# A change to a kernel

A Trainium2 kernel in Tile. Each change is traced through the code before it is run; then its result is given, and at the end why.

## The inputs

From the reference program:

~~~python
D_MODEL = 1024
BATCH = 1
SEQ = 256
DEPTH = 2
CTX_LEN = 256
GRID_W = 64
ATTN_HEADS = 8
ATTN_KV_HEADS = 2
HEAD_DIM = 64
WINDOW = 128
WBLOCK = 128
ROPE_THETA = 10000.0
HG_HEADS = 4
HG_DK = 128
HG_DV = 128
HG_CHUNK = 64
N_EXPERTS = 16
EXPERT_FF = 1024
CAPACITY_FACTOR = 2
N_MOD = 6
LN_EPS = 1e-6
DEEPNORM_ALPHA = (2 * DEPTH) ** 0.25
DEEPNORM_BETA = (8 * DEPTH) ** -0.25
ATTN_Q_DIM = ATTN_HEADS * HEAD_DIM
ATTN_KV_DIM = ATTN_KV_HEADS * HEAD_DIM
HG_K_DIM = HG_HEADS * HG_DK
HG_V_DIM = HG_HEADS * HG_DV
IN_SIZES = (ATTN_Q_DIM, ATTN_KV_DIM, ATTN_KV_DIM, HG_K_DIM, HG_K_DIM, HG_K_DIM, HG_V_DIM, HG_V_DIM, D_MODEL, D_MODEL)
IN_DIM = sum(IN_SIZES)
kernel_name = 'hybrid_swa_hgrn2_ecmoe_diffusion_block'
_drawn_inputs = setup_inputs
def setup_inputs(seed: int = 0) -> dict:
    key = jax.random.key(seed)
    ks = jax.random.split(key, 24)
    f32 = jnp.float32
    def nrm(k, shape, scale):
        return jax.random.normal(k, shape, f32) * scale
    D = D_MODEL
    return {
        'x': nrm(ks[0], (BATCH, SEQ, D), 1.0),
        'c': nrm(ks[1], (BATCH, D), 1.0),
        'ctx': nrm(ks[2], (BATCH, CTX_LEN, D), 1.0),
        'c_ctx': nrm(ks[3], (D,), 1.0),
        'w_mod': nrm(ks[4], (DEPTH, D, N_MOD * D), D ** -0.5),
        'b_mod': nrm(ks[5], (DEPTH, N_MOD * D), 0.02),
        'w_in': nrm(ks[6], (DEPTH, D, IN_DIM), D ** -0.5),
        'attn_sink': nrm(ks[7], (DEPTH, ATTN_HEADS), 1.0),
        'hgrn_lb_fw': nrm(ks[8], (DEPTH, HG_K_DIM), 0.5),
        'hgrn_lb_bw': nrm(ks[9], (DEPTH, HG_K_DIM), 0.5),
        'hgrn_norm_g': 1.0 + nrm(ks[10], (DEPTH, HG_V_DIM), 0.02),
        'w_branch_attn': nrm(ks[11], (DEPTH, ATTN_Q_DIM, D), DEEPNORM_BETA * ATTN_Q_DIM ** -0.5),
        'w_branch_hgrn': nrm(ks[12], (DEPTH, HG_V_DIM, D), DEEPNORM_BETA * HG_V_DIM ** -0.5),
        'w_out': nrm(ks[13], (DEPTH, D, D), DEEPNORM_BETA * D ** -0.5),
        'w_router': nrm(ks[14], (DEPTH, D, N_EXPERTS), D ** -0.5),
        'w_gate': nrm(ks[15], (DEPTH, N_EXPERTS, D, EXPERT_FF), D ** -0.5),
        'w_up': nrm(ks[16], (DEPTH, N_EXPERTS, D, EXPERT_FF), D ** -0.5),
        'w_down': nrm(ks[17], (DEPTH, N_EXPERTS, EXPERT_FF, D), DEEPNORM_BETA * EXPERT_FF ** -0.5),
        'ln_g': 1.0 + nrm(ks[18], (DEPTH, 2, D), 0.02),
        'ln_b': nrm(ks[19], (DEPTH, 2, D), 0.02),
    }
def setup_inputs(seed=0):
    import zlib
    import numpy as np
    out = dict(_drawn_inputs(seed))
    spreads = {}
    factors = {'ctx': 10.899,
     'b_mod': 4.84,
     'attn_sink': 48.417,
     'hgrn_lb_fw': 22.03,
     'hgrn_lb_bw': 8.0,
     'hgrn_norm_g': 34.956}
    for name, (base, spread) in spreads.items():
        noise = np.random.default_rng([zlib.crc32(name.encode()), seed]).standard_normal(out[name].shape)
        drawn = base * np.exp(spread * noise) if base else spread * noise
        out[name] = jnp.asarray(drawn.astype(out[name].dtype))
    for name, factor in factors.items():
        out[name] = (out[name] * factor).astype(out[name].dtype)
    return out
~~~

## The kernel

This version passes the check below. Parts that the changes do not touch are left out, as marked.

~~~python
import itertools
import math
from contextlib import ExitStack
import numpy as np
import concourse.bass as bass
import concourse.tile as tile
from concourse import mybir
from concourse._compat import with_exitstack
F32 = mybir.dt.float32
F32R = mybir.dt.float32r
I32 = mybir.dt.int32
AF = mybir.ActivationFunctionType
ALU = mybir.AluOpType
AX = mybir.AxisListType
PSUM = bass.MemoryType.PSUM
D = 1024
KT = D // 128
DEPTH = 2
HEADS = 8
DH = 64
NE = 16
CAP = 32
FF = 1024
HH = 4
IN_DIM = 5376
EPS = 1e-6
ALPHA = (2 * DEPTH) ** 0.25
O_QA, O_KA, O_VA, O_QH, O_ZF, O_ZB, O_IH, O_GH, O_GA, O_GB = (
    0, 512, 640, 768, 1280, 1792, 2304, 2816, 3328, 4352)
C_ID, C_ROT, C_COS, C_SIN, C_WM, C_TRI, C_ONE, C_IOTA, C_SEL, C_SUM, C_END = (
    0, 128, 256, 512, 768, 1024, 1152, 1280, 1312, 1408, 1424)
NEG = -1.0e30
PRI = 100
CH = 150
SPOTS = 24
LATE = (8, 4)
BURST = (1, 5)
WMP = 12
AHEAD = (2, 7)
EARLY = ((7,),(7,))
def _shape_tables():
    cst = np.zeros((128, C_END), np.float32)
    cst[:, C_ID:C_ID + 128] = np.eye(128)
    rot = np.zeros((128, 128), np.float32)
    for m in range(128):
        if m % 32 < 16:
            rot[m + 16, m] = -1.0
        else:
            rot[m - 16, m] = 1.0
    cst[:, C_ROT:C_ROT + 128] = rot
    t = np.arange(256)
    inv = (np.float32(10000.0) ** (-np.arange(16, dtype=np.float32) / np.float32(16))).astype(np.float32)
    for p in range(128):
        d = p % 64
        pos = (t // 64 if d < 32 else t % 64).astype(np.float32)
        ang = (pos * inv[d % 16]).astype(np.float32)
        cst[p, C_COS:C_COS + 256] = np.cos(ang)
        cst[p, C_SIN:C_SIN + 256] = np.sin(ang)
    p, j = np.arange(128)[:, None], np.arange(128)[None, :]
    cst[:, C_WM:C_WM + 128] = np.where(j <= p, 0.0, NEG)
    cst[:, C_WM + 128:C_WM + 256] = np.where(j >= p, 0.0, NEG)
    cst[:, C_TRI:C_TRI + 128] = (p < j)
    cst[:, C_ONE:C_ONE + 128] = 1.0
    cst[:, C_IOTA:C_IOTA + 32] = np.arange(1, 33)[None, :]
    msk = np.zeros((128, 6, 32), np.int32)
    s, u = (np.arange(128) % 32)[:, None], np.arange(32)[None, :]
    for i, m in enumerate((0, 1, 2, 4, 8, 16)):
        if m == 0:
            msk[:, i] = (s == u)
        else:
            msk[:, i] = ((s // (2 * m)) == (u // (2 * m))) & ((s // m) % 2 != (u // m) % 2)
    for j in range(3):
        cst[:, C_SEL + 32 * j:C_SEL + 32 * j + 32] = (np.arange(32) % 2 == j - 1) if j else 1.0
    for e in range(NE):
        cst[np.arange(128) % 32 == e, C_SUM + e] = 1.0
    return cst, msk.reshape(128, 6 * 32)
def _dram(t, offset, pattern):
    return bass.AP(tensor=t.tensor, offset=t.offset + offset, ap=pattern)
def _view(t, offset, pattern):
    return bass.AP(tensor=t.tensor, offset=t.offset + offset, ap=[list(t.ap[0])] + pattern)
def pairs(v, k):
    return v[:, 256 * (k // 2) + k % 2:256 * (k // 2) + 256:2]
class HL:
    def __init__(self, hi, lo):
        self.hi, self.lo = hi, lo
    def __getitem__(self, k):
        return HL(self.hi[k], self.lo[k])
@with_exitstack
def tile_kernel(ctx, tc, x, c, ctx_in, c_ctx, w_mod, b_mod, w_in, attn_sink, lb_fw, lb_bw, norm_g,
# ... lines 90 to 92 left out
    def pool(stack, name, bufs=1, **kw):
        return stack.enter_context(tc.tile_pool(name=name, bufs=bufs, reuse_waits="tile", **kw))
    P = pool(ctx, "P")
    T = pool(ctx, "T")
    PS = ctx.enter_context(tc.tile_pool(name="PS", bufs=1, space=PSUM))
    def ps(tag, bufs):
        return PS.tile([128, 512], F32, name=tag, tag=tag, bufs=bufs)
    def acc():
        return ps("acc", 2)
    def tr():
        return ps("tr", 1)
    def hsb():
        return ps("hs", 1)
    def ob():
        return ps("o", 1)
    def mdb():
        return ps("md", 1)
    turn = [0]
    def tr3():
        turn[0] += 1
        return (tr, hsb, mdb)[turn[0] % 3]()
    def scb():
        return ps("sc", 2)
    def t2(name, tag="t2", bufs=2):
        return T.tile([128, 512], F32, name=name, tag=tag, bufs=bufs)
    def te(name):
        return t2(name, "te", 2)
    def tp(name):
        return t2(name, "tp", 1)
    def in_order(chain, ins):
        if chain:
            tc.add_manual_dep(ins.ins, chain[0].ins.name,
                              mybir.DependencyInfo(mybir.DependencyClass.NoSync, mybir.DependencyReason.DATA),
                              reason="order")
        chain[:] = [ins]
    def mm3(p, a, b, start, stop, **kw):
        mm(p, a.hi, b.hi, start=start, stop=False, **kw)
        mm(p, a.hi, b.lo, start=False, stop=False, **kw)
        mm(p, a.lo, b.hi, start=False, stop=stop, **kw)
    first = []
# ... lines 133 to 135 left out
    cst = P.tile([128, C_END], F32, name="cst")
    in_order(first, nc.sync.dma_start(cst[:, :128], cst_d[:, :128]))
    ident = cst[:, C_ID:C_ID + 128]
    nhalf = P.tile([128, 8], F32, name="nhalf")
    nc.gpsimd.memset(nhalf, -0.5)
    neg = P.tile([128, 1], F32, name="neg")
# ... lines 142 to 144 left out
    ccol = P.tile([128, 16], F32, name="ccol")
    nc.vector.tensor_copy(ccol, pt[:, :16])
    scol = P.tile([128, KT, 32], F32, name="scol")
    nc.gpsimd.memset(scol, 0.0)
    sg = P.tile([128, 16], F32, name="sg")
# ... lines 150 to 152 left out
    msk = P.tile([128, 6, 32], I32, name="msk")
    nc.gpsimd.dma_start(msk.rearrange("p b c -> p (b c)"), msk_d)
    sink = P.tile([128, DEPTH, HEADS], F32, name="sink")
# ... lines 156 to 161 left out
    cols = P.tile([128, 24], F32, name="cols")
    nc.vector.tensor_copy(cols, pt[:, :24])
    ng = cols[:, 16:24]
    lbc = P.tile([128, 2, HH], F32, name="lbc")
    olb = P.tile([128, 2, HH], F32, name="olb")
    lt = P.tile([128, 4, 2, HH], F32, name="lt")
# ... lines 168 to 179 left out
    MT = {l: P.tile([128, 12, 4, 2], F32, name=f"modT{l}") for l in range(DEPTH)}
    BM = P.tile([128, DEPTH, 12, 4], F32, name="bmod")
# ... lines 182 to 194 left out
    def mod_cols(l, pm, a, q0, dq, ns):
        nc.vector.tensor_copy(a, pm[:, 0:256])
        pt = mdb()
        for m in range(2):
            nc.tensor.transpose(pt[:, 128 * m:128 * m + 128], pairs(a, m) if q0 in (6, 8) else a[:, 128 * m:128 * m + 128], ident)
        pv = pt[:, 0:256].rearrange("p (m q j r) -> p q j m r", m=2, q=2, j=2)
        for s in range(ns):
            for q in range(2):
                nc.vector.tensor_tensor(MT[l][:, q0 + dq * q, :, s].rearrange("p (j m) -> p j m", j=2), pv[:, q, :, :, s],
                                        BM[:, l, q0 + dq * q].rearrange("p (j m) -> p j m", j=2), op=ALU.add)
    def mod_first(M0, g):
        pm = mdb()
        for k in range(0, KT, 2):
            w = M0.tile([128, 2, 2, 256], F32, name="wmod", bufs=8)
            for a in range(2):
                in_order(first, nc.sync.dma_start(w[:, :, a], _dram(w_mod, k * 128 * 6 * D + a * D + 256 * g,
                                                                    [[6 * D, 128], [128 * 6 * D, 2], [1, 256]])))
            for kk in range(2):
                for j in range(4):
                    mm(pm[32 * j:32 * j + 32, 0:128], scol[:, k + kk, :], w[:, kk, j // 2, 128 * (j % 2):128 * (j % 2) + 128],
                       start=(k + kk == 0), stop=(k + kk == KT - 1))
        a = t2("row")[:, 0:128]
        nc.vector.tensor_copy(a, pm[:, 0:128])
        pt = mdb()
        nc.tensor.transpose(pt[:, 0:128], a, ident)
        pv = pt[:, 0:128].rearrange("p (q b r) -> p q b r", q=2, b=2)
        m = 2 * (g % 2)
        for s in range(2):
            nc.vector.tensor_tensor(MT[0][:, g // 2:4:2, m:m + 2, s], pv[:, :, :, s], BM[:, 0, g // 2:4:2, m:m + 2], op=ALU.add)
    def mod_steps(l, q0, ns):
        state = {}
        def load(k, md):
            w = md.tile([128, 1024], F32, name="wmod", tag="wmod", bufs=2)
            ins = nc.sync.dma_start(w, _dram(w_mod, l * D * 6 * D + k * 128 * 6 * D + 512 * q0, [[6 * D, 128], [1, 1024]]))
            if first:
                in_order(first[:], ins)
            state[k] = w
        def work(k, md):
            if k == 0:
                state["p"] = mdb()
            pm, w = state["p"], state.pop(k)
            for j in range(4):
                mm(pm[32 * j:32 * j + 32, 0:256], scol[:, k, :], w[:, 256 * j:256 * j + 256],
                   start=(k == 0), stop=(k == KT - 1))
            if k < KT - 1:
                return
            mod_cols(l, pm, md.tile([128, 256], F32, name="mrow", tag="mrow", bufs=1), q0, 1, ns)
        return [(lambda md, k=k: load(k, md), lambda md, k=k: work(k, md)) for k in range(KT)]
    def mcol(l, sec, k, s):
        return MT[l][:, 2 * sec + k // 4, k % 4, s:s + 1]
    def bcast_rows(l, sec, dst, S, after=()):
        for s in range(S):
            for h in range(2):
                p = tr3()
                for m in range(4):
                    ins = nc.tensor.transpose(p[:, 128 * m:128 * m + 128],
                                              MT[l][:, 2 * sec + h, m, s:s + 1].to_broadcast([128, 128]), ident)
                    if after:
                        in_order(list(after), ins)
                nc.scalar.copy(dst[:, s, 512 * h:512 * h + 512], p)
    pows = []
    def ln_stats(src, n, seq=None):
        st = T.tile([128, 2, 6], F32, name="st", tag="st" + n, bufs=2)
        mv = T.tile([128, 3], F32, name="mv", tag="mv" + n, bufs=3)
        for h in range(2):
            ins = nc.vector.bn_stats(st[:, h], src[:, 512 * h:512 * h + 512])
            if seq is not None:
                in_order(seq, ins)
        return ln_scale(st, mv, seq)
    def ln_scale(st, mv, seq=None):
        ins = nc.vector.bn_aggr(mv[:, 0:2], st)
        if seq is not None:
            in_order(seq, ins)
        ins = nc.vector.tensor_scalar(mv[:, 2:3], mv[:, 1:2], EPS, None, op0=ALU.add)
        if seq is not None:
            in_order(seq, ins)
        pows.append(nc.gpsimd.tensor_tensor(mv[:, 2:3], mv[:, 2:3], nhalf[:, 0:1], op=ALU.pow))
        return mv[:, 0:1], mv[:, 2:3]
    def ln_plain(dst, src, act=False, both=False, seq=None):
        mu, r = ln_stats(src, "p", seq)
        if both:
            nc.vector.tensor_scalar(dst[:, 0:512], src[:, 0:512], mu, r, op0=ALU.subtract, op1=ALU.mult)
            dst, src = dst[:, 512:], src[:, 512:]
        if act:
            m = T.tile([128, 1], F32, name="mr", tag="mr", bufs=2)
            nc.gpsimd.tensor_tensor(m, mu, r, op=ALU.mult)
            pows.append(nc.gpsimd.tensor_tensor(m, m, neg, op=ALU.mult))
            nc.scalar.activation(dst, src, AF.Identity, bias=m, scale=r)
        else:
            nc.vector.tensor_scalar(dst, src, mu, r, op0=ALU.subtract, op1=ALU.mult)
    def ln_params(l, i, dst, after=None):
        for d, src in zip(dst, (ln_g, ln_b)):
            if after:
                in_order(after, nc.sync.dma_start(d, _dram(src, (2 * l + i) * D, [[0, 128], [1, D]])))
            else:
                nc.gpsimd.dma_start(d, _dram(src, (2 * l + i) * D, [[0, 128], [1, D]]))
    def ln_affine(dst, src, lnp, share=False):
        mu, r = ln_stats(src, "a")
        nc.vector.scalar_tensor_tensor(dst, src, mu, lnp[0], op0=ALU.subtract, op1=ALU.mult)
        if share:
            nc.scalar.mul(dst, dst, r)
            nc.gpsimd.tensor_add(dst, dst, lnp[1])
        else:
            nc.vector.scalar_tensor_tensor(dst, dst, r, lnp[1], op0=ALU.mult, op1=ALU.add)
    def transposed(xh, s, k, sink_fn, p):
        for j in range(2):
            for i in range(2):
                nc.tensor.transpose(p[:, 256 * j + 128 * i:256 * j + 128 * i + 128],
                                    xh(2 * s + i)[:, 128 * (k + j):128 * (k + j) + 128], ident)
        for j in range(2):
            sink_fn(k + j, p[:, 256 * j:256 * j + 256], j)
    def modulate(eng, o, i, l, sec_sh, sec_sc, k, s):
        if eng:
            nc.vector.tensor_scalar(o, i, mcol(l, sec_sc, k, s), mcol(l, sec_sh, k, s), op0=ALU.mult, op1=ALU.add)
        else:
            nc.scalar.activation(o, i, AF.Identity, bias=mcol(l, sec_sh, k, s), scale=mcol(l, sec_sc, k, s))
    def to_uT(l, uT, xh, streams, banks=None, ks=range(0, KT, 2)):
        for k in ks:
            for s in streams:
                u = te("u")
                def sink_fn(kk, p, j):
                    modulate(j, u[:, 256 * j:256 * j + 256], p, l, 0, 1, kk, s)
                transposed(xh, s, k, sink_fn, banks[(k // 2 + 2 * s) % 4]() if banks else (tr, hsb, scb, scb, ob, acc)[(k + s) % 6]())
                d = uT[:, k:k + 2, 256 * s:256 * s + 256]
                uv = u.rearrange("p (a b) -> p a b", a=2)
                cast[:] = [nc.scalar.copy(d.hi, uv)]
                sub = nc.vector.tensor_sub(d.lo, uv, d.hi)
        return sub
    XX = []
    ready = []
    cast = []
    sX, sZ = ExitStack(), ExitStack()
    def new_X():
        for i, v in enumerate((x, ctx_in)):
            XP = pool(sX if i else ctx, f"X{i}", side="right")
            xt = XP.tile([128, 2, D], F32, name=f"X{i}")
            nc.gpsimd.dma_start(xt, _dram(v, 0, [[D, 128], [128 * D, 2], [1, D]]))
            XX.extend(xt[:, j, :] for j in range(2))
        return XX
    def xh_first(s0):
        L = pool(s0, "L0")
        xh0 = L.tile([128, 4, D], F32, name="xh0")
        for t in range(4):
            xi = L.tile([128, D], F32, name="xi", bufs=4)
            nc.scalar.dma_start(xi, (x if t < 2 else ctx_in)[0, 128 * (t % 2):128 * (t % 2) + 128, :])
            ln_plain(xh0[:, t, :], xi)
        return lambda t: xh0[:, t, :]
    def front(l, fillers, X=None, finish=None):
        last = l == DEPTH - 1
        S = 1 if last else 2
        NT = 2 * S
        TQ = 128 * NT
        wbase = l * D * IN_DIM
        st = ExitStack()
        HLp = pool(st, f"HL{l}")
        RW = pool(st, f"RW{l}")
        WM = pool(st, f"WM{l}")
        sU, sC = ExitStack(), ExitStack()
        def raw(name):
            return RW.tile([128, 2048], F32, name=name, tag="raw", bufs=3 if last else 2)
# ... lines 355 to 360 left out
        def filler(f):
            if f:
                f[0](WM)
                behind.append(f[1])
            if len(behind) > 0 or not f and behind:
                behind.pop(0)(WM)
        def fill():
            todo[0] += 1
            for _ in range(BURST[1] if last and todo[0] == BURST[0] else 0):
                filler(fillers.pop(0))
                todo[1] += 1
            while fillers and todo[1] * SPOTS < (todo[0] - 2) * nfill:
                filler(fillers.pop(0))
                todo[1] += 1
        H = pool(st, f"H{l}")
        U = pool(sU, f"U{l}")
        attnT = H.tile([128, 4, TQ], F32, name="attnT", tag="attnT")
        hgT = H.tile([128, 4, TQ], F32, name="hgT")
        qT = H.tile([128, 4, TQ], F32, name="qT", tag="qT")
        uT = HL(*(U.tile([128, KT, 512], F32R, name="uT" + n) for n in "hl"))
        def split(w, k, Z=None, busy=None, held=None):
            n = w.shape[1]
            hi = (Z or HLp).tile([128, 2048], F32R, name="wh", tag="wh", bufs=2)[:, :n]
            lo = (Z or HLp).tile([128, 2048], F32R, name="wl", tag="wl", bufs=2)[:, :n]
            for i in range(2):
                r = slice(n // 2 * i, n // 2 * i + n // 2)
                ins = nc.scalar.copy(hi[:, r], w[:, r])
                if held:
                    in_order([held], ins)
            busy = busy or ((nc.vector, None), (nc.gpsimd, None))
            n //= len(busy)
            for i, (eng, after) in enumerate(busy):
                r = slice(n * i, n * i + n)
                ins = eng.tensor_sub(lo[:, r], w[:, r], hi[:, r])
                if after:
                    in_order([after], ins)
            return HL(*(v.rearrange("p (k n) -> p k n", k=k) for v in (hi, lo)))
        def cols_tile(*segs, busy=None, held=None):
            fill()
            w = raw("win")
            wv = w.rearrange("p (k n) -> p k n", k=KT)
            o = 0
            for off, n in segs:
                ins = nc.sync.dma_start(wv[:, :, o:o + n], _dram(w_in, wbase + off, [[IN_DIM, 128], [128 * IN_DIM, KT], [1, n]]))
                in_order(first if l == 0 and not chained else first[:], ins)
                o += n
            return split(w, KT, None, busy, held)
        def fm(w, j, n, p=None, ks=range(KT)):
            p = acc() if p is None else p
            for k in ks:
                mm3(p[:, :n], w[:, k, 128 * j:128 * j + 128], uT[:, k, 0:n], k == 0, k == KT - 1)
            return p
        def hg_q(h, w, j, p=None):
            p = p or fm(w, j, TQ)
            q = C.tile([128, TQ], F32, name="qraw", bufs=2)
            sgt = t2("sgt")
            nc.scalar.activation(sgt[:, :TQ], p[:, :TQ], AF.Sigmoid)
            nc.vector.tensor_mul(q, p[:, :TQ], sgt[:, :TQ])
            return q
        def hg_z(h, d, w, j, K, F, p=None):
            p = p or fm(w, j, 512)
            nc.scalar.activation(F[:, d], p, AF.Sigmoid)
            nc.scalar.activation(K[:, d], p, AF.Sigmoid, scale=-1.0)
            if l > 0:
                dd = 1 - d
                nc.vector.tensor_scalar(F[:, d], F[:, d], olb[:, dd, h:h + 1], lbc[:, dd, h:h + 1],
                                        op0=ALU.mult, op1=ALU.add)
                nc.vector.tensor_scalar(K[:, d], K[:, d], olb[:, dd, h:h + 1], None, op0=ALU.mult)
        def hg_chain(h, q, K, F):
            Q = C.tile([128, 2, TQ], F32, name="Q")
            Dg = C.tile([128, NT, 32], F32, name="Dg")
            AT = C.tile([128, NT, 128], F32, name="AT", bufs=2)
            A1 = C.tile([128, S, 2, 128], F32, name="A1")
            A2 = C.tile([128, 2, 256], F32, name="A2")
            def mask(i):
                return msk[:, i, None, :].to_broadcast([128, NT, 32])
            def sums(Pr, sel, p, start, stop):
                pr = Pr.rearrange("p (t b u) -> p b t u", b=4, u=32)
                for b in range(4):
                    mm(p[32 * b:32 * b + 32, 0:32 * NT].rearrange("p (t u) -> p t u", u=32),
                       cst[:, C_SEL + 32 * sel:C_SEL + 32 * sel + 32], pr[:, b], start=start, stop=stop)
            def take(i, p):
                pv = p[:, :32 * NT].rearrange("p (t u) -> p t u", u=32)
                if i == 0:
                    nc.vector.tensor_tensor(Dg, pv, mask(0), op=ALU.mult)
                else:
                    nc.vector.copy_predicated(Dg, mask(i), pv)
# ... lines 448 to 455 left out
            def update(m):
                f, nf = Fm[0], 512 // m
                if m < 128:
# ... lines 459 to 463 left out
                    fn = C.tile([128, 2, nf // 2], F32, name=f"F{2 * m}")
# ... lines 465 to 485 left out
            for i, m in ((3, 4), (4, 8), (5, 16)):
                KM = tp("KM")[:, :TQ]
# ... lines 488 to 540 left out
        def hg_out(h, A, ihv):
# ... lines 542 to 552 left out
            hg = C.tile([128, TQ], F32, name="hg")
            nc.scalar.activation(hg, p[:, :TQ], AF.Square)
            r = T.tile([128, 4], F32, name="hr", tag="hr", bufs=2)[:, :NT]
# ... lines 556 to 564 left out
        def rope(dst, praw):
            qr = t2("qr")
            nc.scalar.copy(qr[:, 0:256], praw)
            p = tr()
            mm(p[:, :256], cst[:, C_ROT:C_ROT + 128], qr[:, 0:256], start=True, stop=True)
            nc.vector.tensor_tensor(qr[:, 256:512], p[:, :256], cst[:, C_SIN:C_SIN + 256], op=ALU.mult)
            nc.gpsimd.tensor_mul(qr[:, 0:256], qr[:, 0:256], cst[:, C_COS:C_COS + 256])
            nc.vector.tensor_add(dst, qr[:, 0:256], qr[:, 256:512])
        def attention(s, i2, qT, kT, va):
# ... lines 574 to 578 left out
            for g in range(2):
                eT = C.tile([128, 4, 4, 128], F32, name="eT")
                for i in range(4):
# ... lines 582 to 589 left out
                    v4 = T.tile([128, 6], F32, name="v4", tag="v4", bufs=4)
# ... lines 591 to 612 left out
        def chains():
            nonlocal C, kT, va, ihv
            C = pool(sC, f"C{l}")
            kT = C.tile([128, 4, 512], F32, name="kT")
            va = C.tile([128, 4, 128], F32, name="va")
            ihv = C.tile([128, 4, 512], F32, name="ihv")
        def blk_gate(h, w, j, p=None):
            p = p or fm(w, j, TQ)
            nc.scalar.activation(hgT[:, h, :], p[:, :TQ], AF.Sigmoid)
            nc.vector.tensor_mul(hgT[:, h, :], hgT[:, h, :], p[:, :TQ])
        def blk_ka(w, j):
            p = fm(w, j, 512)
            kr = t2("kr")
            rope(kr[:, 0:256], p[:, 0:256])
            nc.scalar.copy(kr[:, 256:512], p[:, 256:512])
            for g in range(2):
                for h in range(2):
                    (nc.scalar.copy if h else nc.vector.tensor_copy)(kT[64 * h:64 * h + 64, 2 * g + h, :],
                                                                     kr[64 * g:64 * g + 64, :])
        def blk_va(w, j):
            p = fm(w, j, 512)
            vr = t2("vr")
            nc.scalar.copy(vr, p)
            pt = tr()
            for t in range(4):
                nc.tensor.transpose(pt[:, 128 * t:128 * t + 128], vr[:, 128 * t:128 * t + 128], ident)
            nc.vector.tensor_copy(va.rearrange("p a b -> p (a b)"), pt)
        def blk_qa(i, w, j):
            p = fm(w, j, TQ)
            rope(qT[:, i, 0:256], p[:, 0:256])
            if S == 2:
                nc.scalar.copy(qT[:, i, 256:512], p[:, 256:512])
        def blk_ih(j, w):
            for t in range(4):
                p = acc()
                for k in range(KT):
                    mm3(p[:, :256], uT[:, k, 128 * t:128 * t + 128], w[:, k, :], k == 0, k == KT - 1)
                nc.scalar.copy(ihv[:, t, 256 * j:256 * j + 256], p[:, :256])
        def head_w(h, i=None):
            if i is None:
                return [head_w(h, i) for i in range(2)]
            if i:
                return cols_tile((O_ZB + 128 * h, 128), (O_GH + 128 * h, 128))
            return cols_tile((O_QH + 128 * h, 128), (O_ZF + 128 * h, 128))
        def head_in(h, ps=None):
            K = C.tile([128, 2, 512], F32, name="K", bufs=2)
            F = C.tile([128, 2, 512], F32, name="F", bufs=2)
            w = None if ps else head_w(h, 0)
            q = hg_q(h, w, 0, ps and ps[0])
            hg_z(h, 1, w, 1, K, F, ps and ps[1])
            w = None if ps else head_w(h, 1)
            hg_z(h, 0, w, 0, K, F, ps and ps[2])
            with tc.high_priority(offset=CH):
                A = hg_chain(h, q, K, F)
            blk_gate(h, w, 1, ps and ps[3])
            return A
        def kv_in():
            nc.gpsimd.memset(kT[64:128, 0:4:2, :], 0.0)
            nc.gpsimd.memset(kT[0:64, 1:4:2, :], 0.0)
            w = cols_tile((O_KA, 256))
            blk_ka(w, 0)
            blk_va(w, 1)
        def q_in(i):
            w = cols_tile((O_QA + 256 * i, 256), busy=marks[i] if marks else None, held=held[i] if held else None)
            for j in range(2):
                blk_qa(2 * i + j, w, j)
        def ih_in(i):
            blk_ih(i, cols_tile((O_IH + 256 * i, 256)))
        marks, held = [], []
        def second(s):
            if s:
                t = X[2:4]
                for i in range(2):
                    finish(s, i)
                    ln_plain(t[i], X[2 * s + i], True, i == 1)
                to_uT(l, uT, lambda i: t[i - 2 * s], (s,))
                ready[:] = []
                sZ.close()
                sX.close()
                chains()
                return
            t = [v.rearrange("p a b -> p (a b)") for v in (attnT, hgT)]
            seq, p, m = [], [], T.tile([128, 2], F32, name="mr2", tag="mr2")
            def shift(i, mu, r):
                in_order(seq, nc.vector.scalar_tensor_tensor(m[:, i:i + 1], mu, -1.0, r, op0=ALU.mult, op1=ALU.mult))
            finish(0, 0, None, seq)
            for part in range(3):
                finish(0, 0, part, seq)
            mu, r = ln_stats(X[0], "p", seq)
            p.append(pows[-1])
            finish(0, 1, 0, seq)
            shift(0, mu, r)
            a = nc.scalar.activation(t[0], X[0], AF.Identity, bias=m[:, 0:1], scale=r)
            finish(0, 1, 1, seq)
            finish(0, 1, 2, seq)
            mu, r = ln_stats(X[1], "p", seq)
            p.append(pows[-1])
            shift(1, mu, r)
            nc.scalar.activation(t[1][:, 512:], X[1][:, 512:], AF.Identity, bias=m[:, 1:2], scale=r)
            in_order(seq, nc.vector.tensor_scalar(t[1][:, :512], X[1][:, :512], mu, r, op0=ALU.subtract, op1=ALU.mult))
            chain = to_uT(l, uT, lambda i: t[i], (0,), (scb, ob, scb, acc))
            ready[:] = [chain]
            marks.extend(([(nc.gpsimd, p[0])] * 3 + [(nc.gpsimd, p[1])], [(nc.vector, chain)] * 2))
            held.extend((None, a))
        sgs = {}
        def gate(b, n2):
            w = cols_tile(((O_GA, O_GB)[b] + 128 * n2, 256))
            for j in range(2):
                p = fm(w, j, TQ)
                v = H.tile([128, TQ], F32, name="sgs", tag="sgs", bufs=2 * ahead)
                nc.scalar.activation(v, p[:, :TQ], AF.Sigmoid)
                sgs[b, n2 + j] = v
        order = [(b, n2) for n2 in range(0, KT, 2) for b in range(2)]
        pending = list(order)
        def next_gate():
            gate(*pending.pop(0))
        att = lambda s, i: attention(s, i, qT, kT, va) if s < S else None
        A = {}
        if last:
            second(0)
            q_in(0)
            q_in(1)
# ... lines 735 to 751 left out
        else:
            with ExitStack() as s0:
                xh0 = xh_first(s0)
                M0 = pool(s0, "M0")
                segs = ((O_QH, O_ZF), (O_ZB, O_GH))
                ws0, rw0 = [], []
                for i in range(2):
                    fill()
                    rw0.append(raw("win").rearrange("p (k n) -> p k n", k=KT))
                    ws0.append(HL(*(HLp.tile([128, 2048], F32R, name="w" + n, tag="w" + n, bufs=2).rearrange(
                        "p (k n) -> p k n", k=KT) for n in "hl")))
                def first_w(g):
                    ks = slice(2 * g, 2 * g + 2)
                    for i in range(2):
                        for j in range(2):
                            in_order(first, nc.sync.dma_start(rw0[i][:, ks, 128 * j:128 * j + 128], _dram(
                                w_in, wbase + 256 * g * IN_DIM + segs[i][j], [[IN_DIM, 128], [128 * IN_DIM, 2], [1, 128]])))
                    for i in range(2):
                        in_order(cast, nc.scalar.copy(ws0[i].hi[:, ks], rw0[i][:, ks]))
                        (nc.gpsimd if i else nc.vector).tensor_sub(ws0[i].lo[:, ks], rw0[i][:, ks], ws0[i].hi[:, ks])
                for g in range(5):
                    if g < 4:
                        mod_first(M0, g)
                        to_uT(l, uT, xh0, range(2), (scb, ob, scb, scb), (2 * g,))
                        first_w(g)
                    if g == 0:
                        ps0 = [acc(), acc(), hsb(), tr()]
                    if g == 3:
                        chained.append(1)
                    for i in range(4 if g else 0):
                        fm(ws0[i // 2], i % 2, TQ, ps0[i], range(2 * g - 2, 2 * g))
                in_order(first, nc.sync.dma_start(cst[:, 128:], cst_d[:, 128:]))
            chains()
            A[0] = head_in(0, ps0)
# ... lines 786 to 805 left out
        X = X or new_X()
        TG = TQ // 2
        yin = {}
        for g in (1, 0):
            Y = pool(sR, f"Y{g}{l}", side="right")
            yin[g] = HL(*(Y.tile([128, KT, TG], F32R, name="yin" + n) for n in "hl"))
        sG = ExitStack()
        G = pool(sG, f"G{l}", side="right")
        ah = []
        for b, src in enumerate((attnT, hgT)):
            v = HL(G.tile([128, 4, TQ], F32R, name=f"ah{b}h"),
                   H.tile([128, 4, TQ], F32R, name=f"ah{b}l", tag=("qT", "attnT")[b]))
# ... lines 818 to 843 left out
        def out_w(h, kh):
            w = raw("wo")
            nc.sync.dma_start(w.rearrange("p (k n) -> p k n", k=4),
                              _dram(w_out, l * D * D + 512 * kh * D + 512 * h, [[D, 128], [128 * D, 4], [1, 512]]))
            wo[h, kh] = split(w, 4, None if h else WO)
        for i, bn in enumerate(order):
            if 0 < i <= len(order) - ahead:
                next_gate()
                if i == len(order) - ahead:
                    sU.close()
                    WO = pool(st, f"WO{l}")
# ... lines 855 to 882 left out
    def moe(l, X, M, slots):
        last = l == DEPTH - 1
        S = 1 if last else 2
        NT = 2 * S
        loads = []
        def eload(src, e):
            ts = []
            for h in range(4):
                w = next(slots)()
                w = w.rearrange("p (k n) -> p k n", k=2)
                in_order(loads, nc.sync.dma_start(w, _dram(src, (l * NE + e) * D * FF + 256 * h * FF, [[2 * FF, 128], [FF, 2], [1, FF]])))
                ts.append(w)
            return ts
        def eload_cols(src, e):
            ts = []
            for h in range(4):
                w = next(slots)().rearrange("p (k n) -> p k n", k=KT)
                for i in range(2):
                    in_order(loads, nc.sync.dma_start(w[:, i::2], _dram(src, (l * NE + e) * D * FF + i * FF + 256 * h,
                                                                        [[2 * FF, 128], [256 * FF, KT // 2], [1, 256]])))
                ts.append(w)
            return ts
        def wrow(ts, k):
            return ts[k // 2][:, k % 2]
# ... lines 907 to 913 left out
        bcol = T.tile([128, 2], F32, name="bcol", tag="bcol")
# ... lines 915 to 923 left out
        def route(s):
            pb = hsb if s else tr
            pl = pb()
            aff = T.tile([128, 2, NE], F32, name="aff", tag="aff", bufs=2)
            wk = t2("wk")[:NE, :]
            afT, wk = wk[:, 0:256], wk[:, 256:512]
            for i in range(2):
# ... lines 931 to 945 left out
                r4 = T.tile([128, 4], F32, name="r4", tag="r4", bufs=2)
# ... lines 947 to 953 left out
            mx = T.tile([NE, 8], F32, name="mx", tag="mx", bufs=2)
# ... lines 955 to 965 left out
            mk = T.tile([128, 2, NE], F32, name="mk", tag="mk", bufs=2)
            return aff, mk, pt[:, :2 * NE].rearrange("p (i e) -> p i e", i=2)
        OHs = {}
        def onehot(gi, s):
            if s == 0:
                OHs[gi % 2] = (M.get("OH") or late["OH"]) if gi % 2 else OH
            mk = rt[s][1 if gi else 2]
            nc.vector.tensor_tensor(OHs[gi % 2][:, 2 * s:2 * s + 2], iota,
                                    mk[:, :, 4 * gi:4 * gi + 4, None].to_broadcast([128, 2, 4, CAP]), op=ALU.is_equal)
            if gi == 0:
                nc.vector.tensor_copy(*rt[s][1:])
        def weights(gi, s):
            OW = t2("OW")[:, :256].rearrange("p (i e c) -> p i e c", i=2, c=CAP)
# ... lines 979 to 984 left out
            if gi == 3 and s == 0:
# ... lines 986 to 994 left out
                o4s.append(o4)
        def gather(gi, s, after=()):
            for k4 in range(0, KT, 4):
                p = tr3() if gi else (ob, acc)[k4 // 4]()
# ... lines 999 to 1009 left out
        for s in range(S):
            with tc.high_priority(offset=PRI):
                rt.append(route(s))
        OH = tp("OH")[:, :256 * S].rearrange("p (t e c) -> p t e c", e=4, c=CAP)
        for s in range(S):
# ... lines 1015 to 1017 left out
        def combine(gi, s):
            for t in range(2 * s, 2 * s + 2):
                for hh in range(2):
                    hs = slice(512 * hh, 512 * hh + 512)
                    p = tr3() if gi < 3 else (scb, hsb)[hh]()
                    mm(p, M["oT"][:, s, 128 * (t % 2):128 * (t % 2) + 128], Y[:, s, hs], start=True, stop=True)
                    if gi == 0:
                        ins = nc.vector.scalar_tensor_tensor(X[t][:, hs], X[t][:, hs], ALPHA, p, op0=ALU.mult, op1=ALU.add)
                    else:
                        ins = nc.vector.tensor_add(X[t][:, hs], X[t][:, hs], p)
                    if ready:
                        in_order(list(ready), ins)
        end, stats = [], []
        def end_begin():
            for t in range(2):
                for hh in range(2):
                    hs = slice(512 * hh, 512 * hh + 512)
                    p = (tr, hsb, mdb, scb)[2 * t + hh]()
                    mm(p, ident, X[t][:, hs], start=True, stop=False, skip_group_check=True)
                    mm(p, M["oT"][:96, 0, 128 * t:128 * t + 128], Y[:96, 0, hs], start=False, stop=False, skip_group_check=True)
                    end.append(p)
                stats.append((T.tile([128, 4, 6], F32, name="st", tag="st4", bufs=2), T.tile([128, 3], F32, name="mv", tag="mva", bufs=3)))
        def end_products(c, py, hT, w, Yc):
            cs = slice(256 * (c % 2), 256 * (c % 2) + 256)
            for kt in range(KT):
                j, m = kt // NB, kt % NB
                r = MW * (kt % G)
                mm(py[r:r + MW, cs], hT[:, 128 * m + MW * j:128 * m + MW * j + MW], w[:, kt], start=(kt < G), stop=(kt >= KT - G))
            nc.vector.tensor_tensor(Yc, py[:, cs], g2[:, 256 * c:256 * c + 256], op=ALU.mult)
        def end_first(c, Yc):
            cs = slice(256 * (c % 2), 256 * (c % 2) + 256)
            for t in range(2):
                p = end[2 * t + c // 2]
                mm(p[:, cs], o4s[0][:, 128 * t:128 * t + 128], Yc, start=False, stop=True, skip_group_check=True)
            for t in range(2):
                nc.vector.bn_stats(stats[t][0][:, c], end[2 * t + c // 2][:, cs])
        def end_second(c, Yc):
            v = Y[96:128, 1, 256 * c:256 * c + 256]
            nc.gpsimd.tensor_copy(v, Yc[32:64])
            nc.gpsimd.tensor_add(v, v, Yc[96:128])
        G = 2 if S == 2 else 4
        MW = 128 // G
        NW = FF // G
        NB = NW // 128
        for gi in range(4):
# ... lines 1063 to 1131 left out
        ln_params(l, 1, lnp, loads)
        def finish(s, i, part=None, seq=None):
            t = 2 * s + i
            if s:
                if i == 0:
                    combine(3, s)
                ln_affine(X[t], X[t], lnp)
            elif part is None:
                stats[:] = [ln_scale(*v, seq) for v in stats]
            elif part < 2:
                hs = slice(512 * part, 512 * part + 512)
                in_order(seq, nc.vector.scalar_tensor_tensor(X[t][:, hs], end[2 * t + part], stats[t][0], lnp[0][:, hs],
                                                             op0=ALU.subtract, op1=ALU.mult))
            else:
                in_order(seq, nc.vector.scalar_tensor_tensor(X[t], X[t], stats[t][1], lnp[1], op0=ALU.mult, op1=ALU.add))
        def finish_out():
            sc = [ln_scale(*v) for v in stats]
            m = T.tile([128, 1], F32, name="mr", tag="mr", bufs=2)
# ... lines 1150 to 1170 left out
    X, sR, st = front(0, fillers)
    sR.close()
    st.close()
    def moe_pools(l, st, S, zones, right=()):
        M, slots, once = {}, [], []
# ... lines 1176 to 1178 left out
        for z, names in enumerate((right,) + zones if right else zones):
            Z = pool(sZ, f"ZR{l}", side="right") if names is right else pool(st, f"Z{l}{z}")
            for n in names:
                if isinstance(n, int):
                    for i in range(n):
                        w = 2304 if z == 2 + (right != ()) else 2048
                        slots.append(lambda Z=Z, i=i, w=w: Z.tile([128, w], F32, name=f"w{i}", tag=f"w{i}")[:, :2048])
                elif n not in shapes:
                    once.append(lambda Z=Z, n=n: Z.tile([128, 2048], F32, name="w" + n, tag=n))
                    parts.append((n, lambda Z=Z, n=n: Z.tile([128, 2048], F32, name=n, tag=n)))
                else:
                    M[n] = Z.tile([128] + shapes[n], F32, name=n, tag=n)
                    if n == ("xh" if l else "xs"):
                        M["lnp"] = lambda Z=Z, n=n: (lambda v: (v[:, 0], v[:, 1]))(Z.tile([128, 2, D], F32, name="lnp", tag=n))
# ... lines 1193 to 1213 left out
    X, sR, st = front(1, sum((mod_steps(1, q0, 1) for q0 in (4, 6, 8, 10)), []), XX, finish)
# ... lines 1215 to 1220 left out
_INS = ['x', 'c', 'ctx', 'c_ctx', 'w_mod', 'b_mod', 'w_in', 'attn_sink', 'hgrn_lb_fw', 'hgrn_lb_bw',
        'hgrn_norm_g', 'w_branch_attn', 'w_branch_hgrn', 'w_out', 'w_router', 'w_gate', 'w_up', 'w_down',
        'ln_g', 'ln_b']
_OUTS = [((1, 256, 1024), 'float32')]
def kernel(**inputs):
# ... lines 1226 to 1233 left out
    cst, msk = _shape_tables()
    named += [("cst", cst), ("msk", msk)]
    for name, a in named:
        arrays[f"in_{name}_dram"] = a
        args.append(nc.dram_tensor(f"in_{name}_dram", a.shape, _mybir.dt.from_np(a.dtype), kind="ExternalInput").ap())
    for i, (shape, dtype) in enumerate(_OUTS):
        dt = _mybir.dt.from_np(_np.dtype(dtype))
        args.append(nc.dram_tensor(f"out_{i}_dram", shape, dt, kind="ExternalOutput").ap())
# ... lines 1242 to 1247 left out
~~~

## The check

Each version is built for the chip and then run in the instruction-level simulator with its race detector on. The run must end, and the outputs must be finite and agree with the reference within bounds. A version can fail by a data race, a semaphore race, a deadlock, NaN or inf, wrong values, a read of memory that it has not written, or a refusal by the build. The simulator fills memory that was never written with NaN and refuses most reads of bytes that still belong to an earlier tile. Tile gives a tile its slot at its first write; tiles of one tag take their slots in the order in which the code first writes them, while other ready work may be reordered; a deadlock over slots is found when the kernel is built.

## Change 1, to the kernel above

~~~diff
--- before.py
+++ after.py
@@ -205,7 +205,7 @@
     def mod_first(M0, g):
         pm = mdb()
         for k in range(0, KT, 2):
-            w = M0.tile([128, 2, 2, 256], F32, name="wmod", bufs=8)
+            w = M0.tile([128, 2, 2, 256], F32, name="wmod", bufs=6)
             for a in range(2):
                 in_order(first, nc.sync.dma_start(w[:, :, a], _dram(w_mod, k * 128 * 6 * D + a * D + 256 * g,
                                                                     [[6 * D, 128], [128 * 6 * D, 2], [1, 256]])))
@@ -378,24 +378,16 @@
         hgT = H.tile([128, 4, TQ], F32, name="hgT")
         qT = H.tile([128, 4, TQ], F32, name="qT", tag="qT")
         uT = HL(*(U.tile([128, KT, 512], F32R, name="uT" + n) for n in "hl"))
-        def split(w, k, Z=None, busy=None, held=None):
+        def split(w, k, Z=None):
             n = w.shape[1]
             hi = (Z or HLp).tile([128, 2048], F32R, name="wh", tag="wh", bufs=2)[:, :n]
             lo = (Z or HLp).tile([128, 2048], F32R, name="wl", tag="wl", bufs=2)[:, :n]
-            for i in range(2):
+            for i, eng in enumerate((nc.vector, nc.gpsimd)):
                 r = slice(n // 2 * i, n // 2 * i + n // 2)
-                ins = nc.scalar.copy(hi[:, r], w[:, r])
-                if held:
-                    in_order([held], ins)
-            busy = busy or ((nc.vector, None), (nc.gpsimd, None))
-            n //= len(busy)
-            for i, (eng, after) in enumerate(busy):
-                r = slice(n * i, n * i + n)
-                ins = eng.tensor_sub(lo[:, r], w[:, r], hi[:, r])
-                if after:
-                    in_order([after], ins)
+                nc.scalar.copy(hi[:, r], w[:, r])
+                eng.tensor_sub(lo[:, r], w[:, r], hi[:, r])
             return HL(*(v.rearrange("p (k n) -> p k n", k=k) for v in (hi, lo)))
-        def cols_tile(*segs, busy=None, held=None):
+        def cols_tile(*segs):
             fill()
             w = raw("win")
             wv = w.rearrange("p (k n) -> p k n", k=KT)
@@ -404,7 +396,7 @@
                 ins = nc.sync.dma_start(wv[:, :, o:o + n], _dram(w_in, wbase + off, [[IN_DIM, 128], [128 * IN_DIM, KT], [1, n]]))
                 in_order(first if l == 0 and not chained else first[:], ins)
                 o += n
-            return split(w, KT, None, busy, held)
+            return split(w, KT)
         def fm(w, j, n, p=None, ks=range(KT)):
             p = acc() if p is None else p
             for k in ks:
@@ -637,8 +629,8 @@
             for t in range(4):
                 nc.tensor.transpose(pt[:, 128 * t:128 * t + 128], vr[:, 128 * t:128 * t + 128], ident)
             nc.vector.tensor_copy(va.rearrange("p a b -> p (a b)"), pt)
-        def blk_qa(i, w, j):
-            p = fm(w, j, TQ)
+        def blk_qa(i, w, j, p=None):
+            p = p or fm(w, j, TQ)
             rope(qT[:, i, 0:256], p[:, 0:256])
             if S == 2:
                 nc.scalar.copy(qT[:, i, 256:512], p[:, 256:512])
@@ -673,12 +665,11 @@
             blk_ka(w, 0)
             blk_va(w, 1)
         def q_in(i):
-            w = cols_tile((O_QA + 256 * i, 256), busy=marks[i] if marks else None, held=held[i] if held else None)
+            w = cols_tile((O_QA + 256 * i, 256))
             for j in range(2):
                 blk_qa(2 * i + j, w, j)
         def ih_in(i):
             blk_ih(i, cols_tile((O_IH + 256 * i, 256)))
-        marks, held = [], []
         def second(s):
             if s:
                 t = X[2:4]
@@ -692,28 +683,62 @@
                 chains()
                 return
             t = [v.rearrange("p a b -> p (a b)") for v in (attnT, hgT)]
-            seq, p, m = [], [], T.tile([128, 2], F32, name="mr2", tag="mr2")
+            m = T.tile([128, 2], F32, name="mr2", tag="mr2", bufs=1)
+            raws, ws = [], []
+            for i in range(2):
+                fill()
+                w = raw("win").rearrange("p (k n) -> p k n", k=KT)
+                in_order(first[:], nc.sync.dma_start(w, _dram(w_in, wbase + O_QA + 256 * i, [[IN_DIM, 128], [128 * IN_DIM, KT], [1, 256]])))
+                raws.append(w)
+                ws.append(HL(*(HLp.tile([128, 2048], F32R, name="w" + n, tag="w" + n, bufs=2).rearrange(
+                    "p (k n) -> p k n", k=KT) for n in "hl")))
+            seq, pool_seq, act_seq = [], [], []
+            def high(i, h):
+                ks = slice(4 * h, 4 * h + 4)
+                in_order(act_seq, nc.scalar.copy(ws[i].hi[:, ks], raws[i][:, ks]))
+            def low(i, c, eng, chain):
+                ks = slice(2 * c, 2 * c + 2)
+                in_order(chain, eng.tensor_sub(ws[i].lo[:, ks], raws[i][:, ks], ws[i].hi[:, ks]))
             def shift(i, mu, r):
-                in_order(seq, nc.vector.scalar_tensor_tensor(m[:, i:i + 1], mu, -1.0, r, op0=ALU.mult, op1=ALU.mult))
+                in_order(seq, nc.vector.tensor_scalar(m[:, i:i + 1], mu, -1.0, r, op0=ALU.mult, op1=ALU.mult))
             finish(0, 0, None, seq)
+            for ins in pows[-2:]:
+                in_order(pool_seq, ins)
+            high(0, 0)
+            low(0, 0, nc.gpsimd, pool_seq)
             for part in range(3):
                 finish(0, 0, part, seq)
             mu, r = ln_stats(X[0], "p", seq)
-            p.append(pows[-1])
+            in_order(pool_seq, pows[-1])
+            low(0, 1, nc.gpsimd, pool_seq)
             finish(0, 1, 0, seq)
             shift(0, mu, r)
-            a = nc.scalar.activation(t[0], X[0], AF.Identity, bias=m[:, 0:1], scale=r)
+            in_order(act_seq, nc.scalar.activation(t[0], X[0], AF.Identity, bias=m[:, 0:1], scale=r))
+            high(1, 0)
+            low(1, 0, nc.gpsimd, pool_seq)
             finish(0, 1, 1, seq)
             finish(0, 1, 2, seq)
             mu, r = ln_stats(X[1], "p", seq)
-            p.append(pows[-1])
+            in_order(pool_seq, pows[-1])
+            high(0, 1)
+            high(1, 1)
             shift(1, mu, r)
-            nc.scalar.activation(t[1][:, 512:], X[1][:, 512:], AF.Identity, bias=m[:, 1:2], scale=r)
+            in_order(act_seq, nc.scalar.activation(t[1][:, 512:], X[1][:, 512:], AF.Identity, bias=m[:, 1:2], scale=r))
             in_order(seq, nc.vector.tensor_scalar(t[1][:, :512], X[1][:, :512], mu, r, op0=ALU.subtract, op1=ALU.mult))
-            chain = to_uT(l, uT, lambda i: t[i], (0,), (scb, ob, scb, acc))
+            low(1, 1, nc.gpsimd, pool_seq)
+            low(0, 2, nc.gpsimd, pool_seq)
+            low(1, 2, nc.gpsimd, pool_seq)
+            chain = to_uT(l, uT, lambda i: t[i], (0,), (scb, ob, scb, ob))
             ready[:] = [chain]
-            marks.extend(([(nc.gpsimd, p[0])] * 3 + [(nc.gpsimd, p[1])], [(nc.vector, chain)] * 2))
-            held.extend((None, a))
+            seq = [chain]
+            low(0, 3, nc.vector, seq)
+            low(1, 3, nc.vector, seq)
+            ps = [acc(), acc(), hsb(), tr()]
+            for k in range(0, KT, 2):
+                for j in range(4):
+                    fm(ws[j // 2], j % 2, TQ, ps[j], (k, k + 1))
+            for j in range(4):
+                blk_qa(j, None, 0, ps[j])
         sgs = {}
         def gate(b, n2):
             w = cols_tile(((O_GA, O_GB)[b] + 128 * n2, 256))
@@ -730,8 +755,6 @@
         A = {}
         if last:
             second(0)
-            q_in(0)
-            q_in(1)
             next_gate()
             next_gate()
             second(1)
@@ -754,21 +777,22 @@
                 xh0 = xh_first(s0)
                 M0 = pool(s0, "M0")
                 segs = ((O_QH, O_ZF), (O_ZB, O_GH))
-                ws0, rw0 = [], []
+                ws0 = []
                 for i in range(2):
                     fill()
-                    rw0.append(raw("win").rearrange("p (k n) -> p k n", k=KT))
                     ws0.append(HL(*(HLp.tile([128, 2048], F32R, name="w" + n, tag="w" + n, bufs=2).rearrange(
                         "p (k n) -> p k n", k=KT) for n in "hl")))
                 def first_w(g):
-                    ks = slice(2 * g, 2 * g + 2)
+                    ks, rw = slice(2 * g, 2 * g + 2), []
                     for i in range(2):
+                        w = M0.tile([128, 2, 256], F32, name="wfirst", bufs=4)
                         for j in range(2):
-                            in_order(first, nc.sync.dma_start(rw0[i][:, ks, 128 * j:128 * j + 128], _dram(
+                            in_order(first, nc.sync.dma_start(w[:, :, 128 * j:128 * j + 128], _dram(
                                 w_in, wbase + 256 * g * IN_DIM + segs[i][j], [[IN_DIM, 128], [128 * IN_DIM, 2], [1, 128]])))
-                    for i in range(2):
-                        in_order(cast, nc.scalar.copy(ws0[i].hi[:, ks], rw0[i][:, ks]))
-                        (nc.gpsimd if i else nc.vector).tensor_sub(ws0[i].lo[:, ks], rw0[i][:, ks], ws0[i].hi[:, ks])
+                        rw.append(w)
+                    for i, w in enumerate(rw):
+                        in_order(cast, nc.scalar.copy(ws0[i].hi[:, ks], w))
+                        (nc.gpsimd if i else nc.vector).tensor_sub(ws0[i].lo[:, ks], w, ws0[i].hi[:, ks])
                 for g in range(5):
                     if g < 4:
                         mod_first(M0, g)
@@ -1019,7 +1043,7 @@
             for t in range(2 * s, 2 * s + 2):
                 for hh in range(2):
                     hs = slice(512 * hh, 512 * hh + 512)
-                    p = tr3() if gi < 3 else (scb, hsb)[hh]()
+                    p = tr3() if gi < 3 else scb()
                     mm(p, M["oT"][:, s, 128 * (t % 2):128 * (t % 2) + 128], Y[:, s, hs], start=True, stop=True)
                     if gi == 0:
                         ins = nc.vector.scalar_tensor_tensor(X[t][:, hs], X[t][:, hs], ALPHA, p, op0=ALU.mult, op1=ALU.add)
~~~

### Trace

1. Hunks in order.
- `mod_first`: tag `wmod` in M0 goes from 8 to 6 slots of 4 KiB.
- `split`, `cols_tile`, `q_in`: the `busy`/`held` arguments, `marks` and `held` go away.
- `blk_qa` accepts a ready PSUM tile `p`.
- `second(0)`: two `fill()` calls, two `raw("win")` tiles and two `wh`/`wl` pairs now come before `finish`. Chains `pool_seq` and `act_seq` are new, and `shift` changes its instruction. `to_uT` takes banks `(scb, ob, scb, ob)`. Then `ps = [acc(), acc(), hsb(), tr()]`, `fm` by k pairs, and four `blk_qa`.
- `if last:` drops both `q_in` calls.
- `first_w`: the raw tiles become `wfirst` in M0, 4 slots.
- `combine`: gi = 3 uses `scb()` for both halves.

2. M0 space. A `wmod` tile is 2·2·256·4 = 4096 B, so two slots fewer free 8192 B. A `wfirst` tile is 2·256·4 = 2048 B, and four take 8192 B. The sum is unchanged.

3. Can the `first` chain on the sync queue block on itself with fewer slots? `mod_first` writes four `wmod` tiles per g. At g=1 the third tile (number 6) reuses tile 0, which the g=0 matmuls read. Those matmuls need only `scol` and tile 0. `wfirst` at g=2 reuses the g=0 pair, released by `scalar.copy` and `tensor_sub` of g=0, whose `cast` predecessor is the `to_uT` copy of g=0. At g=3 the picture is the same, one round on. Every wait points to an earlier group, so this place holds.

4. Are all bytes of `ws[i]` in `second(0)` written before `fm` reads them? `high(i, h)` covers k 0-3 and 4-7 for both i. `low(i, c)` is called for c = 0, 1, 2 on gpsimd and c = 3 on vector, for both i. `low(0, 2)` and `low(1, 2)` read hi k 4-5, written by `high(0, 1)` and `high(1, 1)` above them. Coverage is complete, and first writes of `wh` and `wl` come in the order i=0, i=1.

5. Do the early `fill()` calls block? On the first, `BURST` runs five fillers, and `work(0)` calls `mdb()`. The one md slot holds `end[2]`, read last by `finish(0, 1, 0, seq)`, traced later. That read needs the mean `stats[1][0]`, `lnp`, and its predecessors in `seq`, which need `pow` results on gpsimd issued before `low(0, 0)`. It needs no filler and no `high`. Even if the `wmod` load for k=2 stands before the `win` DMA on sync, it waits for `work(0)`, hence for `finish(0, 1, 0)`, which can run. Works 1 to 4 need no vector instruction (`if k < KT - 1: return`). No cycle here.

6. The chains. `pool_seq` is pow, pow, low(0,0), pow of X[0], low(0,1), low(1,0), pow of X[1], and so on. `act_seq` is high(0,0), the Identity of t[0], high(1,0), high(0,1), high(1,1), the Identity of t[1]. The first Identity needs `shift(0)`, which needs the pow of X[0], which stands behind low(0,0) and thus high(0,0) only. low(1,0) needs high(1,0), which follows the Identity in `act_seq`; the pow of X[1] is behind it and only `shift(1)` needs that. These are acyclic.

7. `shift`: `tensor_scalar(m, mu, -1.0, r, op0=mult, op1=mult)` gives (mu·-1)·r, the same value, with an immediate and one `[P, 1]` scalar in fp32. It is legal on VectorE.

8. `to_uT` banks: `(k // 2) % 4` gives sc, o, sc, o for k = 0, 2, 4, 6. `end[3]` occupies one sc slot until `finish(0, 1, 1)`, earlier than `t[1]`. The second `ob` tile waits for the `modulate` readers of the first. That resolves itself.

9. Now the four accumulators. `acc` has 2 slots, `hs` 1, `tr` 1. `ps[3]` takes the only `tr` slot at its first `fm` write (`end[0]`, the previous tr tile, was read by `finish(0, 0, 0)`). Who reads `ps[3]` last? `blk_qa(3, None, 0, ps[3])`: `rope` starts with `nc.scalar.copy(qr[:, 0:256], praw)`. With S = 1 the second copy in `blk_qa` is skipped. So the tr slot is free only after that copy into the fourth `qr`.

10. What does `rope` for j=0 need? `p = tr()` followed by `mm(p[:, :256], cst[:, C_ROT:...], qr...)`. This tr tile is first written after `ps[3]` in code order, so it must wait for `ps[3]` to be released. Can the fourth copy simply run ahead, being on an otherwise ready input?

11. Its destination is `qr = t2("qr")`, and `t2` has `tag="t2", bufs=2`. By hand:
- j=0: `qr0` takes t2 slot A by the scalar copy. Its `mm` waits for tr.
- j=1: `qr1` takes slot B by its copy. Its `mm` waits for tr, behind j=0.
- j=2: `qr2` needs slot A. `qr0` is released after `nc.vector.tensor_add(dst, qr[:, 0:256], qr[:, 256:512])`, which needs `qr[:, 256:512]` from the product of j=0's tr tile.
- j=3: `qr3` follows `qr2` in the tag's order and needs a slot of the same pair.

12. The circle closes: the tr tile of j=0 waits for the reader of `ps[3]`; that reader waits to write `qr3`; `qr3` waits for `qr2` and for releases of `qr0` and `qr1`; both wait for tr tiles. Reordering of ready work cannot break it, since the t2 and tr tiles get their slots in code order. Other t2 tiles before it only take slots away.

13. Does layer 0 show the same shape harmless? There `ps0[3]` is also tr, but `blk_gate` reads it straight into `hgT`, with no t2 tile and no tr tile needed. The difference lies precisely in the `qr` destination. The old `q_in` had `fm` use `acc` only, so tr was free for `rope`.

14. Remaining: `combine` with `scb()` twice per t rotates two sc slots, each released by the vector add; it closes. `ps` as a local list in `second` does not shadow the outer `ps` that `acc` and `tr` call. The omitted parts (`hg_chain`, `attention`, `moe_pools`) do not enter the circle.

15. Weighing: the only fault found is the cycle over the `tr` slot and the two `t2` slots in layer 1's `second(0)`, and it is present on every schedule. The forecast is that the build stops on a slot deadlock before any simulation.

Verdict before the run: it deadlocks (chance of passing: 4 in 100).

### Result

The version deadlocked.

~~~text
DeadlockException: Deadlock detected!
Tile tr_6882 (needed by I-6883, InstMatmult from kernel.py::561) is waiting for a slot of tag 'tr' (without tag= or offset=, a tile's tag is its name) of pool 'PS' (bufs=1); all of that tag's slots are held by tr_6783.
Tile qr_6894 (needed by I-6895, InstTensorCopy from kernel.py::559) is waiting for a slot of tag 't2' of pool 'T' (bufs=2); all of that tag's slots are held by qr_6880, qr_6887.
Tile hs_7086 (needed by I-7087, InstMatmult from kernel.py::302) is waiting for a slot of tag 'hs' (without tag= or offset=, a tile's tag is its name) of pool 'PS' (bufs=1); all of that tag's slots are held by hs_6782.
Tile wh_7486 (needed by I-7488, InstTensorCopy from kernel.py::387) is waiting for a slot of tag 'wh' (without tag= or offset=, a tile's tag is its name) of pool 'HL1' (bufs=2); all of that tag's slots are held by wh_7200, wh_7273.
Tile win_7809 (needed by I-7810, InstDMACopy from kernel.py::396) is waiting for a slot of tag 'raw' of pool 'RW1' (bufs=3); all of that tag's slots are held by win_7484, win_7616, win_7736.
Tile md_10087 (needed by I-10088, InstMatmult from kernel.py::199) is waiting for a slot of tag 'md' (without tag= or offset=, a tile's tag is its name) of pool 'PS' (bufs=1); all of that tag's slots are held by md_9926.
If the tiles on a line above must be live at the same time, raise bufs= for their tag or give some of them another tag.
  line 1266, in kernel: with _tile.TileContext(nc, schedule_with_timeline_sim=True) as tc:
~~~

## Why change 1 failed

Another version passed the same check. Against the failing version:

~~~diff
--- before.py
+++ after.py
@@ -27,8 +27,8 @@
 ALPHA = (2 * DEPTH) ** 0.25
 O_QA, O_KA, O_VA, O_QH, O_ZF, O_ZB, O_IH, O_GH, O_GA, O_GB = (
     0, 512, 640, 768, 1280, 1792, 2304, 2816, 3328, 4352)
-C_ID, C_ROT, C_COS, C_SIN, C_WM, C_TRI, C_ONE, C_IOTA, C_SEL, C_SUM, C_END = (
-    0, 128, 256, 512, 768, 1024, 1152, 1280, 1312, 1408, 1424)
+C_ID, C_ROT, C_COS, C_SIN, C_WM, C_IOTA, C_SEL, C_SUM, C_END = (
+    0, 128, 256, 512, 768, 1024, 1056, 1152, 1168)
 NEG = -1.0e30
 PRI = 100
 CH = 150
@@ -59,8 +59,6 @@
     p, j = np.arange(128)[:, None], np.arange(128)[None, :]
     cst[:, C_WM:C_WM + 128] = np.where(j <= p, 0.0, NEG)
     cst[:, C_WM + 128:C_WM + 256] = np.where(j >= p, 0.0, NEG)
-    cst[:, C_TRI:C_TRI + 128] = (p < j)
-    cst[:, C_ONE:C_ONE + 128] = 1.0
     cst[:, C_IOTA:C_IOTA + 32] = np.arange(1, 33)[None, :]
     msk = np.zeros((128, 6, 32), np.int32)
     s, u = (np.arange(128) % 32)[:, None], np.arange(32)[None, :]
@@ -686,7 +684,6 @@
             m = T.tile([128, 2], F32, name="mr2", tag="mr2", bufs=1)
             raws, ws = [], []
             for i in range(2):
-                fill()
                 w = raw("win").rearrange("p (k n) -> p k n", k=KT)
                 in_order(first[:], nc.sync.dma_start(w, _dram(w_in, wbase + O_QA + 256 * i, [[IN_DIM, 128], [128 * IN_DIM, KT], [1, 256]])))
                 raws.append(w)
@@ -717,6 +714,8 @@
             high(1, 0)
             low(1, 0, nc.gpsimd, pool_seq)
             finish(0, 1, 1, seq)
+            fill()
+            fill()
             finish(0, 1, 2, seq)
             mu, r = ln_stats(X[1], "p", seq)
             in_order(pool_seq, pows[-1])
@@ -737,7 +736,7 @@
             for k in range(0, KT, 2):
                 for j in range(4):
                     fm(ws[j // 2], j % 2, TQ, ps[j], (k, k + 1))
-            for j in range(4):
+            for j in (3, 0, 1, 2):
                 blk_qa(j, None, 0, ps[j])
         sgs = {}
         def gate(b, n2):
~~~

The rule comes from the code and the message: a tag's slots are finite, and a slot is freed only after its tile's last use, here its last reader. `ps = [acc(), acc(), hsb(), tr()]` puts the fourth Q accumulator in the single `tr` slot (tr_6783). `for j in range(4)` then calls `rope` in the order 0, 1, 2, 3. The copies for j=0 and j=1 take both `t2` slots (qr_6880, qr_6887). The rotation matmul of j=0, I-6883, wants tr_6882, so it waits for tr_6783. That tile's last reader is the copy of j=3, whose `qr` comes in tag order after qr_6894 of j=2. qr_6894 waits for a slot from qr_6880 or qr_6887, and each stays live until its own `tensor_add`, which needs its rotation result. The circle closes. hs_6782 is `ps[2]`, held because its reader is I-6895; the other lines of the message are likely followers.

Before the change, `q_in` used `fm` with `acc()` only, so `tr` was free for `rope`.

The order `(3, 0, 1, 2)` cures it: the first copy reads `ps[3]` while `t2` can still move, and `tr` is freed before the first rotation matmul. The dropped constants and moved `fill()` calls do not touch this circle.

On a chip. The build stops while the instructions are being ordered, so no program exists and nothing reaches a chip.

The trace in hindsight. Steps 9 to 12 decided it, and the message names the same tiles: one `tr`, two `qr`, and the matmul of j=0.

Step 6 is false in "only `shift(1)` needs that": the pow of X[1] gives `r`, which the `nc.scalar.activation` with `scale=r` and the `nc.vector.tensor_scalar` of `t[1]` also read. Its finding of no cycle still stands.

Step 14's claim that the omitted parts "do not enter the circle" rested on left-out lines; the first two lines of the message bear it out, as they close by themselves. Step 5's view of the early `fill()` calls stays not run alone, since the passing version also moves them.

To carry over. When a change keeps several accumulators live at once in PSUM tags that their consumer also allocates, follow each accumulator to its last reader and check that this reader can get its destination slot before the consumer asks for the same tag.
